# A change to a kernel

A Trainium2 kernel in Tile. Each change is traced through the code before it is run; then its result is given, and at the end why.

## The inputs

From the reference program:

~~~python
D_MODEL = 1024
BATCH = 1
SEQ = 512
DEPTH = 2
HEAD_DIM = 64
N_Q_HEADS = 8
N_KV_HEADS = 2
GQA_GROUP = N_Q_HEADS // N_KV_HEADS
WINDOW = 128
ROPE_THETA = 10000.0
RET_HEADS = 4
RET_QK_DIM = 128
RET_V_DIM = 2 * RET_QK_DIM
RET_CHUNK = 128
RET_THETA = 10000.0
D_FF = 4 * D_MODEL
EPS = 1e-6
ATT_Q = N_Q_HEADS * HEAD_DIM
ATT_KV = N_KV_HEADS * HEAD_DIM
RET_QK = RET_HEADS * RET_QK_DIM
RET_V = RET_HEADS * RET_V_DIM
SPLIT_SIZES = (ATT_Q, ATT_KV, ATT_KV, RET_QK, RET_QK, RET_V, RET_V, D_MODEL, D_MODEL)
W_IN = sum(SPLIT_SIZES)
SPLIT_POINTS = tuple(int(v) for v in np.cumsum(SPLIT_SIZES)[:-1])
kernel_name = "hybrid_swa_sink_retention_gated"
_drawn_inputs = setup_inputs
def setup_inputs(seed: int = 0) -> dict:
    key = jax.random.key(seed)
    ks = jax.random.split(key, 12)
    f32 = jnp.float32
    def nrm(k, shape, fan_in):
        return jax.random.normal(k, shape, f32) * (fan_in ** -0.5)
    return {
        "x": jax.random.normal(ks[0], (BATCH, SEQ, D_MODEL), f32),
        "g_mix": 1.0 + 0.05 * jax.random.normal(ks[1], (DEPTH, D_MODEL), f32),
        "w_in": nrm(ks[2], (DEPTH, D_MODEL, W_IN), D_MODEL),
        "sinks": 0.5 * jax.random.normal(ks[3], (DEPTH, N_Q_HEADS), f32),
        "w_a": nrm(ks[4], (DEPTH, ATT_Q, D_MODEL), ATT_Q),
        "w_b": nrm(ks[5], (DEPTH, RET_V, D_MODEL), RET_V),
        "w_out": nrm(ks[6], (DEPTH, D_MODEL, D_MODEL), D_MODEL),
        "g_mlp": 1.0 + 0.05 * jax.random.normal(ks[7], (DEPTH, D_MODEL), f32),
        "w_up": nrm(ks[8], (DEPTH, D_MODEL, D_FF), D_MODEL),
        "w_down": nrm(ks[9], (DEPTH, D_FF, D_MODEL), D_FF),
        "g_final": 1.0 + 0.05 * jax.random.normal(ks[10], (D_MODEL,), f32),
    }
def setup_inputs(seed=0):
    import zlib
    import numpy as np
    out = dict(_drawn_inputs(seed))
    spreads = {}
    factors = {'sinks': 7.584}
    for name, (base, spread) in spreads.items():
        noise = np.random.default_rng([zlib.crc32(name.encode()), seed]).standard_normal(out[name].shape)
        drawn = base * np.exp(spread * noise) if base else spread * noise
        out[name] = __import__('jax').numpy.asarray(drawn.astype(out[name].dtype))
    for name, factor in factors.items():
        out[name] = (out[name] * factor).astype(out[name].dtype)
    return out
~~~

## The kernel

This version passes the check below. Parts that the changes do not touch are left out, as marked.

~~~python
from contextlib import ExitStack
from functools import partial
import numpy as np
import concourse.bass as bass
import concourse.tile as tile
from concourse import mybir
from concourse._compat import with_exitstack
from concourse.masks import make_identity
F32 = mybir.dt.float32
F32R = mybir.dt.float32r
AF = mybir.ActivationFunctionType
ALU = mybir.AluOpType
AX = mybir.AxisListType
PSUM = bass.MemoryType.PSUM
P = 128
T = 512
D = 1024
KD = D // P
DEPTH = 2
# ... lines 20 to 22 left out
N_KV = 2
RET_HEADS = 4
RET_QK = 128
RET_V = 256
D_FF = 4096
# ... lines 28 to 34 left out
O_RV = O_RK + RET_HEADS * RET_QK
O_RG = O_RV + RET_HEADS * RET_V
O_GA = O_RG + RET_HEADS * RET_V
O_GB = O_GA + D
N_IN = 46
UNIT = 1024
WARM = 10
PACE = 0.8
DEEP = 3
DELAY = 2
# ... lines 45 to 61 stand in the diff
            order += plain("w_up", 4)
        elif what == "pair":
# ... lines 64 to 73 stand in the diff
    for q in range(3):
        for i in range(4):
            seq += [("down", q, i), ("pair", q + 1, i)]
    return seq + [("last", 3, 0)]
def wide(chunk):
    return FIRST_WIDE <= chunk < LAST_WIDE
class Slots:
    def __init__(self, tiles):
        self.free = [[(t, i) for i in range(4)] for t in tiles]
    def one(self):
        part = [f for f in self.free if 0 < len(f) < 4]
        f = min(part, key=len) if part else next(f for f in self.free if f)
        return f.pop(0)
    def four(self):
        i = next(i for i, f in enumerate(self.free) if len(f) == 4)
        got, self.free[i] = self.free[i], []
        return got[0][0], got
    def give(self, *slots):
        for s in slots:
            own = [f for f in self.free if f and f[0][0] is s[0]]
            if own:
                own[0].append(s)
            else:
                next(f for f in self.free if not f).append(s)
def view(slot):
    return slot[0][:, slot[1], :]
@with_exitstack
def decoder(ctx, tc, xT, x_first, w_in, w_a, w_b, w_out, w_up, w_down, tables, decay, band, triangles, g_last, out):
    nc = tc.nc
    weights = {"w_in": w_in, "w_a": w_a, "w_b": w_b, "w_out": w_out, "w_up": w_up, "w_down": w_down}
    const = ctx.enter_context(tc.tile_pool(name="const", bufs=1))
    wpool = ctx.enter_context(tc.tile_pool(name="wpool", bufs=3))
    tmp = ctx.enter_context(tc.tile_pool(name="tmp", bufs=6))
    small = ctx.enter_context(tc.tile_pool(name="small", bufs=6))
    dram = ctx.enter_context(tc.tile_pool(name="dram", bufs=1, space=bass.MemoryType.DRAM))
    ps_mm = ctx.enter_context(tc.tile_pool(name="ps_mm", bufs=5, space=PSUM))
    ps_aux = ctx.enter_context(tc.tile_pool(name="ps_aux", bufs=3, space=PSUM))
# ... lines 111 to 113 left out
        return tmp.tile([P, T], F32, tag="t", name=name)
    def big(name, dtype=F32):
        return tmp.tile([P, 2, T], dtype, tag="big", name=name, bufs=7)
    def bank(pool, name):
        return pool.tile([P, T], F32, tag=pool.name, name=name)
    n_gain, n_sink = 2 * DEPTH * KD, DEPTH * N_Q
    little_x = const.tile([P, P + KD * T], F32, name="x")
    gain = little_x[:, P - n_gain : P]
    sink = little_x[:, P - n_gain - n_sink : P - n_gain]
    eps, half, keep = (little_x[:, a : a + n] for a, n in ((0, 1), (8, N_KV), (16, P // 2)))
    keep = keep.bitcast(mybir.dt.uint8)
# ... lines 125 to 131 stand in the diff
        return (slice(0, UNIT // 2), slice(UNIT // 2, UNIT)) if i < 3 else (slice(0, UNIT),)
    last_low = []
    def raw_tile():
        return wpool.tile([P, UNIT], F32, tag="raw", name="raw")
    x_next = [1]
    def load_x():
        k = x_next[0]
        x_next[0] += 1
        nc.sync.dma_start(x[:, k, :], xT[:, k, :])
    def load_until(n):
        while state["loaded"] < min(n, len(order)):
            i = state["loaded"]
            layer, name, j = order[i][:3]
# ... lines 145 to 154 left out
    LEFT, RIGHT = slice(0, UNIT // 2), slice(UNIT // 2, UNIT)
    park = {at: dram.tile([P, 4, T], F32, name="park_%s_%d" % at) for at in PARKED}
    def is_parked(i):
        return order[i][1] == "pair" and (order[i][4], order[i][2]) in park
    def load_part(i):
        layer, _, j, part, src = order[i]
        one, two = (weights[src][layer, j + a] for a in range(2))
# ... lines 162 to 173 left out
        elif part == 1:
            raws[i] = big("raw2").rearrange("p a t -> p (a t)")
            nc.sync.dma_start(raws[i][:, RIGHT], one[:, RIGHT])
    def raws_ahead(layer, src, j):
        two = [big("ahead").rearrange("p a t -> p (a t)") for _ in range(2)]
        for b, w in enumerate(two):
            nc.sync.dma_start(w, weights[src][layer, j + b])
        return two
    def sums_ahead(src, j, two):
# ... lines 183 to 188 left out
        for n, part in enumerate((s1, w1[:, LEFT], w2[:, RIGHT], w1[:, RIGHT])):
# ... lines 190 to 203 left out
    def split_until(n):
        while state["split"] < min(n, len(order)):
            i = state["split"]
            load_until(i + 3)
            paired = order[i][1] == "pair"
# ... lines 209 to 219 left out
                    wpool.tile([P, UNIT + P], F32R, tag=n, name=n)[:, a : a + UNIT] for n, a in zip(("hi", "lo"), first)
# ... lines 221 to 244 left out
    for _ in range(WARM):
# ... lines 246 to 256 left out
    def products(ps, pairs, start, stop, resume=False):
# ... lines 258 to 263 left out
    def split(hi, lo, src, scale=None):
        if scale is None:
            nc.scalar.activation(hi, src, AF.Copy)
            nc.vector.tensor_tensor(lo, src, f32(hi), ALU.subtract)
        else:
            nc.scalar.activation(hi, src, AF.Copy, scale=scale)
            nc.vector.scalar_tensor_tensor(lo, src, scale, f32(hi), ALU.mult, ALU.subtract)
# ... lines 271 to 292 left out
    def chunk(name, layer, moving, evacuate, rate=1.0):
        hi, lo = unit(name, layer)
        n = len(moving)
        ps = bank(ps_mm, "mm")
        pairs = [((hi[:, k * P : (k + 1) * P], lo[:, k * P : (k + 1) * P]), moving[k]) for k in range(n)]
        advance(rate)
        products(ps, pairs[: n // 2], True, False)
        advance(rate)
        products(ps, pairs[n // 2 :], False, True)
        evacuate(ps)
    def group(name, layer, moving, evacuates, meanwhile=None):
        banks = [bank(ps_mm, "mm") for _ in range(4)]
        for u in range(4):
            hi, lo = unit(name, layer)
            for j in range(2):
                k = 2 * u + j
                for c, ps in enumerate(banks):
                    cols = slice(j * T + c * P, j * T + (c + 1) * P)
                    products(ps, [((hi[:, cols], lo[:, cols]), moving[k])], k == 0, k == KD - 1)
            if meanwhile and u in meanwhile:
                meanwhile[u]()
        return [partial(evacuate, ps) for ps, evacuate in zip(banks, evacuates)]
    def all_of(steps):
        for step in steps:
            step()
    def two_chunks(name, layer, moving, evacuates, meanwhile=None):
        banks = [bank(ps_mm, "mm") for _ in range(2)]
        for u in range(2):
            hi, lo = unit(name, layer)
            for j in range(4):
                k = 4 * u + j
                for c, ps in enumerate(banks):
                    cols = slice((2 * j + c) * P, (2 * j + c + 1) * P)
                    products(ps, [((hi[:, cols], lo[:, cols]), moving[k])], k == 0, k == KD - 1)
            if meanwhile:
                with tc.issue_after(last_low[0]):
                    meanwhile.pop(0)()
        for ps, evacuate in zip(banks, evacuates):
            evacuate(ps)
# ... lines 332 to 338 left out
    def sum_parts(acc, folded=True):
# ... lines 340 to 350 left out
    def inverse_rms_apart(both, n, dest):
# ... lines 352 to 355 left out
        for b in range(NB):
            rows, cols = slice(32 * b, 32 * b + 32), slice(b * P, (b + 1) * P)
# ... lines 358 to 362 left out
    def inverse_rms_halved(both, n, dest):
# ... lines 364 to 368 left out
        for rows, cols in sides:
            nc.scalar.activation(own[rows, :], ps[rows, cols], AF.Sqrt, bias=eps[rows, :], scale=1.0 / n)
        nc.vector.reciprocal(own, own)
        for rows, cols in sides:
            for there, _ in sides:
                nc.scalar.activation(dest[there, cols], own[rows, :], AF.Copy)
    def inverse_rms(both, n, dest):
# ... lines 376 to 381 left out
    def scaled_input(k, which):
        split(*xs[k], x[:, k, :], gain[:, which * KD + k : which * KD + k + 1])
    def squared_input(k, which):
        if k == 0:
            acc_of[which] = tmp.tile([P, T], F32, tag="acc", name="acc", bufs=1)
        square_sum(acc_of[which], x[:, k, :], k == 0)
# ... lines 388 to 398 left out
        two = []
# ... lines 400 to 410 left out
    def end(layer, uT):
        homes.extend(slots.four()[0] for _ in range(4))
# ... lines 413 to 415 left out
        two = [big("x0") for _ in range(2)]
# ... lines 417 to 424 left out
        def multiply(ps, k, b, weights, start, stop, resume=False, at=slice(0, T)):
            hi, lo = weights
            cols, rows = slice((k % 2) * T + at.start, (k % 2) * T + at.stop), slice(b * P, (b + 1) * P)
# ... lines 428 to 442 left out
        ahead = seeded(*steps[0])
# ... lines 444 to 449 left out
        for i, (b, at) in enumerate(steps):
            ps = ahead
            if i + 1 < len(steps):
                ahead = seeded(*steps[i + 1])
# ... lines 454 to 473 left out
    def layer_body(layer):
        g_mix, g_mlp = 2 * layer, 2 * layer + 1
# ... lines 476 to 478 left out
        def forms_home():
            t = slots.four()
            form = t[0].rearrange("p a (b t) -> p (a b) t", t=H).rearrange("p (j k s) t -> p j k s t", k=2, s=2)
            return t, form
        def sum_input(by_form, b, ks):
            (b11, b12), (b21, b22) = ((t[:, :, :H], t[:, :, H:]) for t in b)
            f = [big("sums").rearrange("p a (b t) -> p (a b) t", t=H) for _ in range(2)]
            t1, t2, t3, t4 = f[0][:, 0:2, :], f[0][:, 2:4, :], f[1][:, 0:2, :], f[1][:, 2:4, :]
            def parts_of_forms(j):
                t = by_form[2 * (j // 2) + ks // 2]
                return [t[:, :, :, s, :] for s in range(2)]
            nc.vector.tensor_tensor(t1, b12, b11, ALU.subtract)
            nc.vector.tensor_tensor(t2, b22, t1, ALU.subtract)
            split(*parts_of_forms(0), f[0].rearrange("p (j k) t -> p j k t", k=2))
            nc.vector.tensor_tensor(t3, b22, b12, ALU.subtract)
            nc.vector.tensor_tensor(t4, b21, t2, ALU.subtract)
            split(*parts_of_forms(2), f[1].rearrange("p (j k) t -> p j k t", k=2))
# ... lines 496 to 502 left out
        def form_of(by_form):
            return lambda j: [by_form[2 * (j // 2) + k // 2][:, j % 2, k % 2, :, :] for k in range(4)]
# ... lines 505 to 508 left out
        def narrow_pair(pool, step, form, block, put):
            def multiply(ps, weights, left, moving, start=True):
                hi, lo = weights
                cols = [slice((0 if left else 4 * P) + k * P, (0 if left else 4 * P) + (k + 1) * P) for k in range(4)]
                pairs = [((hi[:, c], lo[:, c]), m if isinstance(m, tuple) else (m[:, 0, :], m[:, 1, :])) for c, m in zip(cols, moving)]
                products(ps, pairs, start, True, not start)
            b, a, e = (bank(pool, "mm")[:, :H] for _ in range(3))
            eu, z = temp("eu"), big("z")
            part = unit("pair", layer)
            multiply(a, part, True, block(0, 0))
            ins = nc.scalar.activation(b, a, AF.Copy).ins
            step(ins)
            multiply(e, part, False, form(0))
            ins = nc.scalar.activation(eu[:, :H], e, AF.Copy).ins
            step(ins)
            part = unit("pair", layer)
            multiply(b, part, True, form(1), False)
            ins = nc.scalar.activation(eu[:, H:], b, AF.Copy).ins
            step(ins)
            multiply(a, part, False, block(1, 0), False)
            step(put(0, FIRST, a, z).ins)
            part = unit("pair", layer)
            multiply(b, part, True, form(2), False)
            ins = nc.vector.tensor_tensor(z[:, 1, SECOND], b, eu[:, :H], ALU.add).ins
            step(ins)
            multiply(e, part, False, block(1, 1), False)
            ins = nc.vector.tensor_tensor(z[:, 0, SECOND], e, eu[:, H:], ALU.add).ins
            step(ins)
            part = unit("pair", layer)
            multiply(b, part, True, form(3), False)
            put(slice(0, 2), SECOND, z[:, :, SECOND], z)
            put(1, FIRST, b, z)
            return z
# ... lines 542 to 599 left out
        def turn_v():
# ... lines 601 to 604 left out
            for g in range(N_KV):
                own, other = slice(64 * g, 64 * g + 64), slice(64 - 64 * g, 128 - 64 * g)
                src = pt.rearrange("p (b e) -> p b e", e=P)[:, :, own]
                both = v_both[g].rearrange("p (b e) -> p b e", e=P)
# ... lines 609 to 612 left out
        def put_q(c):
            def put(ps):
# ... lines 615 to 636 left out
        def attention():
# ... lines 638 to 640 left out
            def transposed(n, c, two):
# ... lines 642 to 651 left out
                if n > 0:
                    for i in range(2):
                        both = two[:, i, :].rearrange("p (g b q) -> p g b q", b=2, q=P)
# ... lines 655 to 659 left out
            def weighted(n):
                at = slice(n * P, (n + 1) * P)
                both = big("whole")
                rest, whole = both[:, 0, :], both[:, 1, :]
                for g in range(N_KV):
# ... lines 665 to 667 left out
                    for kb in kbs:
                        b = n - 1 + kb
                        cols = slice(b * P, (b + 1) * P)
# ... lines 671 to 676 left out
            for n in range(NB):
# ... lines 678 to 680 left out
                for c in range(4):
                    col = layer * N_Q + 2 * c
                    ps = bank(ps_aux, "score")
                    for g in range(N_KV):
                        if n == 0:
                            both = ps[:, 2 * g * P : 2 * (g + 1) * P].rearrange("p (a k) -> p a k", a=2)
# ... lines 687 to 745 left out
        def gate(dest):
            def put(ps):
# ... lines 748 to 751 left out
        def put_gate(c):
            def put(ps):
# ... lines 754 to 759 left out
        def put_ret(box, h):
            def put(ps):
# ... lines 762 to 767 left out
        def qk(h, rate=1.0, between=lambda: None):
            chunk("w_in", layer, xs, put_ret(rk, h), rate)
            between()
            chunk("w_in", layer, xs, put_ret(rq, h), rate)
        rv = {}
        def values(pair, between=lambda: None):
            banks = [bank(ps_mm, "rv") for _ in range(NB)]
            for u in range(4):
                hi, lo = unit("w_in", layer)
                for j in range(2):
                    k = 2 * u + j
                    cols = slice(j * T, (j + 1) * T)
# ... lines 780 to 791 left out
        rg, rg_next, rg_tiles = {}, {}, {}
        def put_rg(i):
            def put(ps):
# ... lines 795 to 810 left out
        class Head:
            def __init__(self, h):
                self.h = h
            def scores(self, js):
                h = self.h
                if js[0] == 0:
                    self.dm = tmp.tile([P, T], F32, tag="acc", name="dm", bufs=1)
                    nc.sync.dma_start(self.dm, decay[:, h, :])
                    self.s = [[slots.one() for _ in range(3)] for _ in range(2)]
                (qh_, ql_), (kh_, kl_) = ([view(s) for s in box[h]] for box in (rq, rk))
                for j in js:
                    n = T - j * P
                    ps = bank(ps_aux, "ret")
                    rows = slice(j * P, (j + 1) * P)
                    s = temp("s")
                    (tile_h, at_h), (tile_l, at_l) = rq[h]
                    if j == NB - 1 and tile_h is tile_l and at_l > at_h:
                        both = tile_h[:, at_h : at_l + 1 : at_l - at_h, j * P :]
                        nc.tensor.matmul(ps[:, : 2 * P], kh_[:, rows], both, start=True, stop=True)
# ... lines 830 to 834 left out
                        nc.vector.tensor_tensor(s[:, :P], s[:, :P], self.dm[:, :P], ALU.mult)
                    else:
                        pairs = [((kh_[:, rows], kl_[:, rows]), (qh_[:, j * P :], ql_[:, j * P :]))]
                        products(ps[:, :n], pairs, True, True)
                        nc.vector.tensor_tensor(s[:, :n], ps[:, :n], self.dm[:, :n], ALU.mult)
                    split(at(self.s, 0, j), at(self.s, 1, j), s[:, :n])
                if js[-1] == NB - 1:
                    slots.give(*rq.pop(h), *rk.pop(h))
                    self.rr, self.sq = [], []
            def outputs(self, e):
                h = self.h
                ps = bank(ps_aux, "r")
                cols = slice((h % 2) * RET_V + e * P, (h % 2) * RET_V + (e + 1) * P)
                for j in range(NB):
                    vhi, vlo = (view(s) for s in rv[h // 2, j])
                    parts = [at(self.s, part, j) for part in range(2)]
                    if j < NB - 1:
                        products(ps[:, j * P :], [((vhi[:, cols], vlo[:, cols]), parts)], j == 0, j == NB - 2)
                last = bank(ps_aux, "last")
                both = view(self.s[0][2])[:, T // 2 :]
                nc.tensor.matmul(last[:, : 2 * P], vhi[:, cols], both, start=True, stop=True)
                nc.tensor.matmul(last[:, :P], vlo[:, cols], both[:, :P], start=False, stop=True, skip_group_check=True)
                if e == 0:
                    self.both = big("rr")
                r = self.both[:, e, :]
                nc.scalar.activation(r, ps, AF.Copy)
                for a in range(2):
                    nc.vector.tensor_tensor(r[:, T - P :], r[:, T - P :], last[:, a * P : (a + 1) * P], ALU.add)
                q = temp("sq")
                nc.scalar.activation(q, r, AF.Square)
                self.rr.append(r)
                self.sq.append(q)
                if e == 1:
                    slots.give(*self.s[0], *self.s[1])
                    if h % 2:
                        for j in range(NB):
                            slots.give(*rv.pop((h // 2, j)))
                    nc.vector.tensor_tensor(q, self.sq[0], q, ALU.add)
# ... lines 873 to 887 stand in the diff
            for head in two:
                for js in ((0, 1), (2, 3)):
                    head.scores(js)
                    yield
            two[0].outputs(0)
            yield
            two[0].outputs(1)
            yield
            two[1].outputs(0)
# ... lines 897 to 907 left out
            while 4 * pair + 3 not in rg:
# ... lines 909 to 912 left out
            for i in (pair, pair + 2):
                homes_r[i] = forms_home()
                by_form_r[i] = homes_r[i][1]
            sum_input(by_form_r, [rg_tiles[2 * pair], rg_tiles[2 * pair + 1]], 2 * pair)
        homes_r, by_form_r = [None] * 4, [None] * 4
        qk(0, PACE)
        for i in range(4):
            chunk("w_in", layer, xs, put_rg(i), PACE)
        to_load, to_sum = [(layer, *at) for at in PARKED], []
        def load_ahead():
            if to_load:
                to_sum.append((*to_load[0][1:], raws_ahead(*to_load.pop(0))))
# ... lines 925 to 928 left out
        with tc.issue_after(last_exp[0]):
            for hs in (slice(0, T // 2), slice(T // 2, T)):
# ... lines 931 to 933 left out
        def ahead():
            if to_sum:
                with tc.issue_after(last_low[0]):
                    sums_ahead(*to_sum.pop(0))
            load_ahead()
        qk(1, between=ahead)
        values(0, ahead)
        aT = [(a_h[:, c, :], a_l[:, c, :]) for c in range(4)]
        for u in range(4):
            hi, lo = unit("w_a", layer)
            for j in range(2):
                c = 2 * u + j
                ps = bank(ps_mm, "mm")
                pairs = []
                for k in range(4):
                    cols = slice(k * 256 + j * P, k * 256 + (j + 1) * P)
                    pairs.append(((hi[:, cols], lo[:, cols]), aT[k]))
                products(ps, pairs, True, True)
                nc.vector.tensor_tensor(mixed[c], mixed[c], ps, ALU.mult)
            if u != 2:
                ahead()
# ... lines 955 to 961 stand in the diff
        background.append(retention(1))
        for i in range(4, 8):
            chunk("w_in", layer, xs, put_rg(i), 1.25)
        gates, gate_tiles, fresh = [], [], []
        def put_aside(c):
            def put(ps):
                if c % 2 == 0:
                    fresh[:] = [big("gb")]
                gate(fresh[0][:, c % 2, :])(ps)
                if c % 2:
                    nc.sync.dma_start(aside[:, c - 1 : c + 1, :], fresh[0])
            return put
        for c in range(KD):
            chunk("w_in", layer, xs, put_aside(c), 1.25)
        drain()
        old_input()
        def gate_tile():
            c = len(gates)
            two = big("gate")
            nc.sync.dma_start(two, aside[:, c : c + 2, :])
            gate_tiles.append(two)
            gates.extend(two[:, j, :] for j in range(2))
        ms = {}
        def split_mixed(c, m):
            hi, lo = slots.one(), slots.one()
            split(view(hi), view(lo), m)
            ms[CROSSED[c]] = (hi, lo)
        def put_mixed(c):
            def put(ps):
                m = gates[c]
                nc.vector.tensor_tensor(m, ps, m, ALU.mult)
                nc.vector.tensor_tensor(m, m, mixed[CROSSED[c]], ALU.add)
                split_mixed(c, m)
            return put
        rT = [tuple(view(s) for s in ret[k]) for k in range(KD)]
        delayed = []
        def delayed_step():
            turn = iter(range(6))
            def step(ins):
                now = next(turn)
                if now in (2, 4) and delayed:
                    with tc.issue_after(ins):
                        delayed.pop(0)()
            return step
        def mixed_pair(c):
            gate_tile()
# ... lines 1008 to 1020 stand in the diff
        for t, _ in homes_r:
            slots.give(*t[1])
# ... lines 1023 to 1029 stand in the diff
        for k in range(KD):
            slots.give(*ret.pop(k))
        homes_m[1::2] = [forms_home() for _ in range(2)]
        by_form_m[:] = [h[1] for h in homes_m]
        sum_input(by_form_m, gate_tiles[2:], 2)
        source = xT if layer == 0 else spill
        for c in range(KD):
            nc.sync.dma_start(x[:, c, :], source[:, c, :])
        new_input()
        def next_input(c):
            scaled_input(c, g_mlp)
            squared_input(c, g_mlp)
        def put_x(c):
            def put(ps):
                nc.vector.tensor_tensor(x[:, c, :], x[:, c, :], ps, ALU.add)
                delayed.append(partial(next_input, c))
            return put
        def add_to_x(c):
            def put(i, at, src, z):
                own = x[:, c + i, at] if isinstance(i, int) else x[:, c : c + 2, at]
                return nc.vector.tensor_tensor(own, own, src, ALU.add)
            return put
        mT = [tuple(view(s) for s in ms[k]) for k in range(KD)]
        def block_m(half, tokens):
            at = slice(tokens * H, tokens * H + H)
            return [tuple(m[:, at] for m in mT[k]) for k in range(4 * half, 4 * half + 4)]
        two_chunks("w_out", layer, [mT[k] for k in CROSSED], [put_x(c) for c in range(2)])
        for c in range(2, KD, 2):
            pool = ps_mm if c == 4 else ps_aux
            narrow_pair(pool, delayed_step(), form_of(by_form_m), block_m, add_to_x(c))
            delayed.extend(partial(next_input, c + i) for i in range(2))
        all_of(delayed)
        for k in range(KD):
            slots.give(*ms.pop(k))
        for t, _ in homes_m:
            slots.give(*t[1])
        def positive(i, at, src, z):
            factor = rms_mlp.value[:, at]
            if not isinstance(i, int):
                factor = factor.unsqueeze(1).broadcast_to([P, 2, H])
            return nc.vector.scalar_tensor_tensor(z[:, i, at], src, 0.0, factor, ALU.max, ALU.mult)
        homes_x = [forms_home() for _ in range(4)]
# ... lines 1072 to 1078 stand in the diff
            nc.vector.scalar_tensor_tensor(t, ps, 0.0, rms_mlp.value, ALU.max, ALU.mult)
            nc.scalar.activation(t, t, AF.Square)
            hi, lo = slots.one(), slots.one()
            split(view(hi), view(lo), t)
            up[0].append((view(hi), view(lo)))
            up_slots[0].extend((hi, lo))
        def up_home():
            if any(len(f) == 4 for f in slots.free):
                t, own = slots.four()
                return t[:, 0:2, :], t[:, 2:4, :], own
            return big("uhi", F32R), big("ulo", F32R), []
        def wide_pair(first, close, pool, step):
            def multiply(ps, weights, left, moving, start=True):
                hi, lo = weights
                more = {} if start else {"skip_group_check": True}
                both = ps.rearrange("p (s t) -> p s t", t=H)
                for k, m in enumerate(moving):
                    c = slice((0 if left else 4 * P) + k * P, (0 if left else 4 * P) + (k + 1) * P)
                    nc.tensor.matmul(both, hi[:, c], m, start=start and k == 0, stop=False, **more)
                    nc.tensor.matmul(ps[:, :H], lo[:, c], m[:, 0, :], start=False, stop=k == 3 and start, **more)
            def join(dest, ps):
                side = temp("side")[:, :H]
                nc.scalar.activation(side, ps[:, H:], AF.Copy)
                nc.vector.tensor_tensor(dest, ps[:, :H], side, ALU.add)
            def join_copied(dest, ps, u):
                nc.vector.tensor_tensor(u[:, :H], u[:, :H], u[:, H:], ALU.add)
                nc.vector.tensor_tensor(u[:, :H], u[:, :H], ps[:, H:], ALU.add)
                nc.vector.tensor_tensor(dest, ps[:, :H], u[:, :H], ALU.add)
            b, a, e = (bank(pool, "mm") for _ in range(3))
            eu, bu, z = temp("eu"), temp("bu"), big("z")
# ... lines 1109 to 1122 left out
            join(z[:, 0, :H], a)
# ... lines 1124 to 1126 left out
            join_copied(z[:, 1, H:], b, eu)
            step(ins)
            multiply(e, part, False, block(1, 1), False)
            join_copied(z[:, 0, H:], e, bu)
# ... lines 1131 to 1133 left out
            for half in (1, 0):
                at = slice(half * H, half * H + H)
                if half == 0:
                    join(z[:, 1, at], b)
                factor = rms_mlp.value[:, at].unsqueeze(1).broadcast_to([P, 2, H])
                nc.vector.scalar_tensor_tensor(z[:, :, at], z[:, :, at], 0.0, factor, ALU.max, ALU.mult)
            return z
        def pair(q, i, late):
            c = 8 * q + 2 * i
            pool = ps_aux if i % 2 == 0 else ps_mm
            turn = iter(range(7))
            def step(ins):
                now = next(turn)
                while late and now == BETWEEN[4 - len(late)]:
                    with tc.issue_after(ins), tc.issue_after(last_low[0]):
                        late.pop(0)()
            z = wide_pair(c == FIRST_WIDE + 2, i == 0 and q > 1, pool, step) if wide(c) else narrow_pair(pool, step, form, block, positive)
            all_of(late)
            late.clear()
            hi, lo, own = up_home()
            for i in range(2):
                nc.scalar.activation(z[:, i, :], z[:, i, :], AF.Square)
# ... lines 1156 to 1166 stand in the diff
                if last:
                    scaled_input(c, g_mix + 2)
                    squared_input(c, g_mix + 2)
                    nc.sync.dma_start(spill[:, c, :], x[:, c, :])
            return put
        def first_hooks():
            def at1():
                rms_mlp.finish()
                sum_input(by_form, scaled_pair(2, g_mlp), 2)
            return {0: lambda: (rms_mlp.prepare(), sum_input(by_form, scaled_pair(0, g_mlp), 0)), 1: at1}
        turning = []
        for what, q, i in mlp_sequence():
            if what == "first":
                late = group("w_up", layer, xs, [put_up] * 4, first_hooks())
            elif what == "pair":
                pair(q, i, late)
                if (q, i) == (3, 3):
                    old_input()
                    for t, _ in homes_x:
                        slots.give(*t[1])
            elif what == "down":
                if (layer, q, i) == (DEPTH - 1, 2, 2):
                    turning = turns(0)
                two_chunks("w_down", layer, up[q], [put_down(2 * i), put_down(2 * i + 1)], turning)
                if i == 3:
                    slots.give(*up_slots[q])
# ... lines 1193 to 1223 stand in the diff
    split_until(1)
    for u in (2, 3):
        for k in (2 * u - 3, 2 * u - 2):
            scaled_input(k, 0)
        split_until(u)
    for k in range(5, KD):
        scaled_input(k, 0)
    for layer in range(DEPTH):
        layer_body(layer)
def _by_chunk(w, cols):
    return w[:, cols].reshape(-1, P, len(cols)).transpose(1, 0, 2)
def _units_group(w, cols):
    t = _by_chunk(w, cols)
    return [t[:, 2 * u : 2 * u + 2].reshape(P, UNIT) for u in range(4)]
def _units_twos(w):
    units = []
    for i in range(0, w.shape[1], 2 * P):
        t = _by_chunk(w, np.arange(i, i + 2 * P))
        units += [t[:, 4 * u : 4 * u + 4].reshape(P, UNIT) for u in range(2)]
    return units
def _units_chunks(w, cols):
    n = UNIT // (w.shape[0] // P)
    return [_by_chunk(w, cols[i : i + n]).reshape(P, UNIT) for i in range(0, len(cols), n)]
def _w_in_units(w):
# ... lines 1248 to 1254 left out
    def pairs(o, h):
        return np.concatenate([o + h * RET_QK + 2 * r(64) + s for s in range(2)])
    def qk(h):
        return _units_chunks(w, pairs(O_RK, h)) + _units_chunks(w, pairs(O_RQ, h))
    units = _units_group(w, np.concatenate([head_k, head_v, heads_q[0], heads_q[1]]))
    units += _units_chunks(w, heads_q[2]) + _units_chunks(w, heads_q[3])
    units += _units_chunks(w, O_GA + r(D))
    units += qk(0)
    units += _units_chunks(w, O_RG + r(T))
    units += qk(1)
    units += _units_group(w, O_RV + r(T))
    units += qk(2) + qk(3)
    units += _units_group(w, O_RV + T + r(T))
    units += _units_chunks(w, O_RG + T + r(T))
    units += _units_chunks(w, O_GB + _crossed(r(D)))
    return units
def _crossed(cols):
    return cols.reshape(KD, P)[list(CROSSED)].reshape(-1)
def _swapped(u):
    return np.concatenate([u[:, UNIT // 2 :], u[:, : UNIT // 2]], 1)
def _out_units(w):
    r = np.arange
    units = _units_twos(w[_crossed(r(D))][:, : 2 * P])
# ... lines 1278 to 1285 stand in the diff
        units.append(np.concatenate([u[:, UNIT // 2 :], u[:, : UNIT // 2]], 1) if i % 2 else u)
    return units
def _down_units(w, last):
    units = []
    for q in range(4):
        rows = w[q * D : (q + 1) * D]
        if q < 3:
            units += _units_twos(rows)
        elif last:
            units += _units_group(rows, np.arange(T)) + _units_group(rows, T + np.arange(T))
        else:
            units += _half_grouped(rows)
# ... lines 1298 to 1305 stand in the diff
    f = np.float32
    pos = np.arange(T, dtype=f)
    inv = np.power(10000.0, -np.arange(32) / 32).astype(f)
    ang = pos[None, :] * np.tile(inv, 4)[:, None]
    sign = np.where(np.arange(P) < 64, f(-1), f(1))[:, None]
    steps = np.append(np.arange(63, dtype=f) * (f(1) / f(63)), f(1))
    theta = f(1.0) / np.power(10000.0, steps.astype(np.float64)).astype(f)
    ang_r = pos[None, :] * np.tile(theta, 2)[:, None]
    rotary = np.stack([np.cos(ang), sign * np.sin(ang), np.cos(ang_r), sign * np.sin(ang_r)], 1).astype(f)
    log_g = np.log(1.0 - 2.0 ** (-5.0 - np.arange(RET_HEADS)))
# ... lines 1316 to 1320 left out
    before = np.arange(P)[None, :] < np.arange(P)[:, None]
    triangles = np.concatenate([before, ~before], 1).astype(np.uint8)
    return rotary, decay, band, triangles
def _laid_out(x, g_mix, w_in, sinks, w_a, w_b, w_out, g_mlp, w_up, w_down, g_final):
    r = np.arange
    turned = r(D).reshape(2, 4, 4, 32).transpose(0, 2, 1, 3).reshape(-1)
    x, w_out = (m[:, :, turned] for m in (x, w_out))
    g_mix, w_in, g_mlp, w_up = (m[:, turned] for m in (g_mix, w_in, g_mlp, w_up))
    w_down = w_down.copy()
    w_down[:, : 3 * D] = w_down[:, : 3 * D, turned]
    w_down[: DEPTH - 1, 3 * D :] = w_down[: DEPTH - 1, 3 * D :, turned]
    wa_rows = np.concatenate([(4 * g + c) * HEAD_DIM + r(HEAD_DIM) for c in range(4) for g in range(2)])
    rotary, decay, band, triangles = _tables()
    gains = np.stack([g for l in range(DEPTH) for g in (g_mix[l], g_mlp[l])])
    heads = np.array([4 * g + c for c in range(4) for g in range(2)])
    xT = np.ascontiguousarray(x[0].T.reshape(KD, P, T).transpose(1, 0, 2))
    gains = gains.reshape(-1, P).T
    sinks = np.broadcast_to(sinks[:, heads].reshape(1, -1), (P, DEPTH * N_Q))
    return {
# ... lines 1340 to 1342 left out
        "w_a": _stack(w_a, lambda w: _units_chunks(w[wa_rows], r(D))),
        "w_b": _stack(w_b, _ret_units),
        "w_out": _stack(w_out, _out_units),
        "w_up": _stack(w_up, _up_units),
        "w_down": np.ascontiguousarray(np.stack([np.stack(_down_units(m, l == DEPTH - 1)) for l, m in enumerate(w_down)])),
# ... lines 1348 to 1351 left out
        "g_last": np.ascontiguousarray(np.broadcast_to(g_final, (P, D))),
# ... lines 1353 to 1368 left out
~~~

## The check

Each version is built for the chip and then run in the instruction-level simulator with its race detector on. The run must end, and the outputs must be finite and agree with the reference within bounds. A version can fail by a data race, a semaphore race, a deadlock, NaN or inf, wrong values, a read of memory that it has not written, or a refusal by the build. The simulator fills memory that was never written with NaN and refuses most reads of bytes that still belong to an earlier tile. Tile gives a tile its slot at its first write; tiles of one tag take their slots in the order in which the code first writes them, while other ready work may be reordered; a deadlock over slots is found when the kernel is built.

## Change 1, to the kernel above

~~~diff
--- before.py
+++ after.py
@@ -45,17 +45,16 @@
 ASIDE = 48
 FIRST_WIDE, LAST_WIDE = 6, 32
 BETWEEN = (0, 2, 4, 5)
-FIRST_LATE = 4
-PARKED = (("w_b", 0), ("w_b", 2), ("w_out", 6), ("w_up", 4), ("w_up", 6))
+PARKED = (("w_b", 0), ("w_b", 2), ("w_b", 4), ("w_out", 6), ("w_up", 4), ("w_up", 6))
 H = T // 2
 CROSSED = (0, 1, 4, 5, 2, 3, 6, 7)
-def unit_order(last):
+def unit_order():
     def plain(name, *at):
         return [(name, i) for i in range(*at)]
     def pairs(src, *firsts):
         return [("pair", j, part, src) for j in firsts for part in range(4)]
     order = plain("w_in", 26) + plain("w_a", 4) + plain("w_in", 26, 46)
-    order += pairs("w_b", 0, 2) + plain("w_b", 4, 8)
+    order += pairs("w_b", 0, 2, 4) + plain("w_b", 6, 8)
     order += plain("w_out", 2) + pairs("w_out", 2, 4, 6)
     for what, q, i in mlp_sequence():
         if what == "first":
@@ -64,10 +63,8 @@
             order += pairs("w_up", 8 * q + 2 * i)
         elif what == "down":
             order += plain("w_down", 8 * q + 2 * i, 8 * q + 2 * i + 2)
-        elif last:
+        else:
             order += plain("w_down", 8 * q, 8 * q + 8)
-        else:
-            order += plain("w_down", 8 * q, 8 * q + FIRST_LATE) + pairs("w_down", *range(8 * q + FIRST_LATE, 8 * q + 8, 2))
     return order
 def mlp_sequence():
     seq = [("first", 0, 0), ("pair", 0, 2), ("pair", 0, 3)]
@@ -125,7 +122,7 @@
     x = little_x[:, P:].rearrange("p (k t) -> p k t", t=T)
     slots = Slots([const.tile([P, 4, T], F32R, name=f"r{i}") for i in range(14)])
     spill, aside = (dram.tile([P, KD, T], F32, name=n) for n in ("spill", "aside"))
-    order = [(layer, *u) for layer in range(DEPTH) for u in unit_order(layer == DEPTH - 1)]
+    order = [(layer, *u) for layer in range(DEPTH) for u in unit_order()]
     raws, parts, homes = {}, {}, []
     state = {"next": 0, "loaded": 0, "split": 0}
     def halves(i):
@@ -873,15 +870,15 @@
                     self.parts = sum_parts(q)
             def norm(self):
                 self.inv = temp("inv")
-                (inverse_rms if self.h == 3 else inverse_rms_apart)(self.parts, RET_V, self.inv)
+                (inverse_rms_halved if self.h == 3 else inverse_rms_apart)(self.parts, RET_V, self.inv)
             def finish(self):
                 h = self.h
+                two = rg_tiles[h]
+                nc.vector.tensor_tensor(two, two, self.inv.unsqueeze(1).broadcast_to([P, 2, T]), ALU.mult)
+                nc.vector.tensor_tensor(two, self.both, two, ALU.mult)
                 for e in range(2):
-                    z = rg.pop(2 * h + e)
-                    nc.vector.tensor_tensor(z, z, self.inv, ALU.mult)
-                    nc.vector.tensor_tensor(z, self.rr[e], z, ALU.mult)
                     hi, lo = slots.one(), slots.one()
-                    split(view(hi), view(lo), z)
+                    split(view(hi), view(lo), rg.pop(2 * h + e))
                     ret[2 * h + e] = (hi, lo)
         def retention(pair):
             two = [Head(2 * pair), Head(2 * pair + 1)]
@@ -955,7 +952,7 @@
         for t in a_t:
             slots.give(*t[1])
         background.append(retention(0))
-        qk(2)
+        qk(2, between=ahead)
         qk(3)
         values(1)
         drain()
@@ -1008,13 +1005,13 @@
             two, own = gate_tiles[c // 2], CROSSED[c]
             def put(i, at, src, z):
                 return nc.vector.tensor_tensor(two[:, i, at], two[:, i, at], src, ALU.mult)
-            narrow_pair(ps_aux if c == 0 else ps_mm, delayed_step(), form_of(by_form_r), block_r, put)
+            narrow_pair(ps_mm if c == 2 else ps_aux, delayed_step(), form_of(by_form_r), block_r, put)
             nc.vector.tensor_tensor(two, two, x[:, own : own + 2, :], ALU.add)
             delayed.extend(partial(split_mixed, c + i, gates[c + i]) for i in range(2))
         def block_r(half, tokens):
             at = slice(tokens * H, tokens * H + H)
             return [tuple(m[:, at] for m in rT[CROSSED[k]]) for k in range(4 * half, 4 * half + 4)]
-        for c in (0, 2):
+        for c in (0, 2, 4):
             mixed_pair(c)
         all_of(delayed)
         delayed.clear()
@@ -1023,7 +1020,7 @@
         homes_m = [forms_home(), None, forms_home(), None]
         by_form_m = [h and h[1] for h in homes_m]
         sum_input(by_form_m, gate_tiles[:2], 0)
-        for c in range(4, KD):
+        for c in range(6, KD):
             if c % 2 == 0:
                 gate_tile()
             chunk("w_b", layer, rT, put_mixed(c))
@@ -1072,7 +1069,6 @@
         by_form = [h[1] for h in homes_x]
         form = form_of(by_form)
         up = [[] for _ in range(4)]
-        last_up = []
         up_slots = [[] for _ in range(4)]
         def put_up(ps):
             t = temp("up")
@@ -1156,11 +1152,6 @@
                 split(hi[:, i, :], lo[:, i, :], z[:, i, :])
                 up[q].append((hi[:, i, :], lo[:, i, :]))
             up_slots[q].extend(own)
-            if q == 3 and layer < DEPTH - 1:
-                if c < D_FF // P - 2:
-                    nc.sync.dma_start(aside[:, c - 24 : c - 22, :], z)
-                else:
-                    last_up.append(z)
         def put_down(c, last=False):
             def put(ps):
                 nc.vector.tensor_tensor(x[:, c, :], x[:, c, :], ps, ALU.add)
@@ -1193,31 +1184,10 @@
             elif layer == DEPTH - 1:
                 end(layer, up[q])
             else:
-                delayed.clear()
-                homes_u = [forms_home() for _ in range(4)]
-                by_form_u = [h[1] for h in homes_u]
-                def again(k):
-                    two = big("again")
-                    nc.sync.dma_start(two, aside[:, k : k + 2, :])
-                    return two
-                sum_input(by_form_u, [again(0), again(4)], 0)
-                sum_input(by_form_u, [again(2), last_up[0]], 2)
                 new_input()
                 all_of(group("w_down", layer, up[q], [put_down(c, True) for c in range(4)]))
-                def block_u(half, tokens):
-                    at = slice(tokens * H, tokens * H + H)
-                    return [tuple(m[:, at] for m in up[q][k]) for k in range(4 * half, 4 * half + 4)]
-                def finish_x(c):
-                    scaled_input(c, g_mix + 2)
-                    squared_input(c, g_mix + 2)
-                    nc.sync.dma_start(spill[:, c, :], x[:, c, :])
-                for c in range(FIRST_LATE, KD, 2):
-                    narrow_pair(ps_aux if c % 4 else ps_mm, delayed_step(), form_of(by_form_u), block_u, add_to_x(c))
-                    delayed.extend(partial(finish_x, c + i) for i in range(2))
-                all_of(delayed)
-                delayed.clear()
-                for t, _ in homes_u:
-                    slots.give(*t[1])
+                for c in range(4, KD):
+                    chunk("w_down", layer, up[q], put_down(c, True))
                 slots.give(*up_slots[q])
     new_input()
     scaled_input(0, 0)
@@ -1278,8 +1248,8 @@
     return units + [_swapped(u) if i % 2 else u for i, u in enumerate(_units_chunks(w, 2 * P + r(D - 2 * P)))]
 def _ret_units(w):
     cols = _crossed(np.arange(D))
-    paired = _units_chunks(w[cols], cols[:T])
-    return [_swapped(u) if i % 2 else u for i, u in enumerate(paired)] + _units_chunks(w, cols[T:])
+    paired = _units_chunks(w[cols], cols[: 6 * P])
+    return [_swapped(u) if i % 2 else u for i, u in enumerate(paired)] + _units_chunks(w, cols[6 * P :])
 def _up_units(w):
     units = _units_group(w, np.arange(T))
     for i, u in enumerate(_units_chunks(w, np.arange(T, D_FF))):
@@ -1298,8 +1268,7 @@
     return units
 def _half_grouped(w):
     r = np.arange
-    paired = _units_chunks(w, r(FIRST_LATE * P, D))
-    return _units_group(w, r(T)) + [_swapped(u) if i % 2 else u for i, u in enumerate(paired)]
+    return _units_group(w, r(T)) + _units_chunks(w, T + r(T))
 def _stack(w, of):
     return np.ascontiguousarray(np.stack([np.stack(of(m)) for m in w]))
 def _tables():
~~~

### Trace

1. The hunks, in order.
   - Constants: `FIRST_LATE` goes; `PARKED` gains `("w_b", 4)`, so one more DRAM tile `park_w_b_4`.
   - `unit_order`: `w_b` becomes pairs 0, 2, 4 plus plain 6, 7; layer 0's last `w_down` quarter becomes 8 plain units.
   - `norm`: head 3 takes `inverse_rms_halved`. `finish`: two `[P, 2, T]` multiplies in place on `rg_tiles[h]`.
   - `qk(2, between=ahead)`: one more call of `ahead`, tag `big`.
   - `mixed_pair`: runs for c = 0, 2, 4; pools ps_aux, ps_mm, ps_aux. The `w_b` chunk loop starts at 6.
   - `last_up`, the copy of z to `aside`, `homes_u`, `again`, `block_u` and `finish_x` go; four `chunk` calls replace two narrow pairs.
   - `_ret_units` and `_half_grouped`: host layout follows.

2. Does the unit order match its consumers? For `w_b`, `mixed_pair` calls `unit("pair", layer)` four times per pair, 12 in all, and `pairs("w_b", 0, 2, 4)` gives 12. The plain units 6 and 7 meet `range(6, KD)`. In layer 0's last quarter, `group` takes 4 units and `range(4, KD)` takes 4, against `plain("w_down", 24, 32)`. The last layer already had 8 plain units. `unit_order()` has one printed caller, and it changed. The printed uses of `FIRST_LATE` are all in removed lines. The counts agree.

3. Does host layout agree for `w_b`? A unit is one column chunk, since `n = 1024 // 8 = 128`. `paired` has crossed rows, columns `cols[: 6 * P]`, giving units 0 to 5, with odd units swapped. Pair c = 4 therefore holds output chunks `CROSSED[4], CROSSED[5]` = 2, 3, second unit swapped as for c = 0 and 2. `block_r` reads `rT[CROSSED[k]]`, matching crossed rows. Units 6 and 7 are `_units_chunks(w, cols[6 * P :])`, rows in natural order, and `chunk` gives `rT` in natural order. The layout agrees.

4. Does layer 0's last `w_down` agree? `_half_grouped` gives 4 grouped units over columns 0 to 511 and 4 chunks over `T + r(T)`, natural rows, unswapped. `chunk("w_down", layer, up[q], ...)` walks `up[3][0..7]` in natural order, as `group` does. The column permutation stays: `w_down[: DEPTH - 1, 3 * D :]` is turned, and x is turned. `put_down(c, True)` adds to x, forms the next layer's scaled input and square sum, and stores to `spill`, the same work as `add_to_x` and `finish_x` together. `new_input()` still precedes all of it. All eight c reach `spill`: 0 to 3 in the group, 4 to 7 in the chunks.

5. Is anything removed still needed? `delayed.clear()` went. `delayed` is created inside `layer_body`; after the `w_out` phase `all_of(delayed)` runs the rest, and nothing later in the layer uses `delayed_step`. The next layer makes a new list. `last_up` and `again` are read only by removed lines. `aside` is then written only by `put_aside`, and read only by `gate_tile`. No reader lost its writer.

6. Does the third `mixed_pair` read the right data? For c = 4, `gate_tile()` sees `len(gates)` = 4 and loads `aside[:, 4:6, :]`, written by `put_aside(5)`. `own` = 2, so `x[:, 2 : 4, :]` is added; `put_mixed` would have added `mixed[2]` and `mixed[3]`. The line giving `mixed` its home is left out, but for c = 2 the passing version adds `x[:, 4:6, :]` where the chunk form has `mixed[4]`, `mixed[5]`, so the same equivalence applies. `put` covers the halves: (0, FIRST), both at SECOND, (1, FIRST). The split of chunks 4 and 5 runs in `all_of(delayed)`, so `ms[2]` and `ms[3]` exist before `mT`. For c = 6, `len(gates)` is 6. `gate_tiles[:2]` and `gate_tiles[2:]` still name the same tiles.

7. Do slots suffice? There are 14 tiles. During the pairs `ret` holds 16 slots (4 tiles), `homes_r` 4 tiles, and `ms` now reaches 12 slots instead of 8. That is 11 tiles if packed, and `one()` prefers partly used tiles. `homes_r` returns before `homes_m` asks for two whole tiles. Afterwards `ms` ends at 16 as before. In the last quarter four tiles fewer are asked for.

8. Can the `big` tag, 7 buffers, lock up? In the pairs the first writes run g0, z0, g1, z1, g2, z2, then two "sums", then g3. With z released at its last read, g0, g1, g2 and two sums make 5, and g0 and g1 end with that `sum_input`. No tile waits for a later one. In `qk(2)`, the sixth raw pair may be loaded in the last `ahead` of `w_a`, held through the first chunk of `qk(2)`, and consumed in `between()`. At rate 1.0, if each `advance` is one step, retention(0) has made only score steps by then, which take no `big`. Even if an "rr" were taken earlier, two `rg_tiles`, two raws, two rr and the table tile `tab` make 7, which still fits; the body of `sums_ahead` is partly left out. This call has no next pair to load beside it.

9. Is every parked tile written? One `ahead` sums at most one pair and loads at most one. Enough calls for five pairs, whatever `values` makes of its hook, plus one more are enough for six. The order follows `PARKED`, and the sixth falls inside layer's `qk(2)`, while the first consumer, the `w_b` units, comes after 50 plain units. `is_parked` compares `(order[i][4], order[i][2])` = `("w_b", 4)`, the key of `park`. Thus the DRAM tile is written in code order before its reads. `tc.issue_after(last_low[0])` points to an already traced instruction, so by itself, slot waits apart, it makes no cycle.

10. Are the new operands of `finish` legal and the same bytes? `sum_input` reads `rg_tiles[2 * pair]` after the old code had multiplied `rg.pop(2 * h + e)`, so those views lie in `rg_tiles[h]`, shape `[P, 2, T]`. `self.both` holds both `r`. The broadcast form `unsqueeze(1).broadcast_to` stands already in `positive`. All operands are SBUF fp32 starting at partition 0, so the Trainium skill's hazard of two VectorE inputs starting in different quadrants does not arise. The split then reads the multiplied views.

11. Is `inverse_rms_halved` sound for head 3? The visible part writes `own[rows, :]` for each side, takes a reciprocal, and copies to `dest[there, cols]` for every side and half, so with two halves `dest` is complete. Its signature matches, and bias `eps[rows, :]` follows the rows. Its matmul lines and whether it wants folded parts are left out. Its parameter is `both`, as in the two other variants, and those take `self.parts`.

12. PSUM: c = 0 and 4 take three ps_aux banks, c = 2 three of five ps_mm banks. `narrow_pair` opens each bank with its own start matmul; `multiply(b, ..., False)` after the copy adds onto bits that the a/e matmul sequence must leave set in b. Correction to the last clause: b is first written by `nc.scalar.activation(b, a, AF.Copy)`, and the Trainium skill says such writes change no `has_written` bits. The result depends on bits left by earlier matmuls in that bank's columns 0 to 255. Does ps_aux for c = 4 have them set? Its earlier user is pair c = 0, with three banks a, b, e: a and e get starts on columns 0 to 255 and b accumulates. The start of each clears its own bank and sets those columns; b's were set by the retention users of ps_aux or the warm-up, since c = 0 already worked there. Between c = 0 and c = 4 no ps_aux user is printed, so all three retain set bits. For c = 2 ps_mm follows full-width chunks. For the first `w_out` pair on ps_aux the preceding user is now c = 4, which leaves the same columns set. Head 3's norm is earlier and may use a ps_aux bank with narrower starts; its lines are left out.

13. Weighing: orders, layouts, counts, slots and parked tiles agree. The riskiest new accesses are b's seeded bank after `inverse_rms_halved` and the third pair on ps_aux; the latter closes with `multiply(b, part, True, form(3), False)`, and its multiplies leave columns 0 to 255 set. No failure follows from the printed lines, so a pass is forecast.

Verdict before the run: it passes the check (chance of passing: 77 in 100).

### Result

The version passed the check. It also gave the right result on a Trainium2 chip.

## Why change 1 passed

A near version deadlocked:

~~~text
DeadlockException: Deadlock detected!
Tile raw_6461 (needed by I-6462, InstDMACopy from kernel.py::173) is waiting for a slot of tag 'raw' (without tag= or offset=, a tile's tag is its name) of pool 'wpool' (bufs=3); all of that tag's slots are held by raw_6300, raw_6302, raw_6459.
Tile sums_6360 (needed by I-6365, InstTensorTensor from kernel.py::493) is waiting for a slot of tag 'big' of pool 'tmp' (bufs=7); all of that tag's slots are held by again_6355, again_6357, raw2_6330, sums_6359, uhi_6170, ulo_6171, z_6246.
Tile dm_8449 (needed by I-8450, InstDMACopy from kernel.py::818) is waiting for a slot of tag 'acc' of pool 'tmp' (bufs=1); all of that tag's slots are held by acc_6444.
[cut]
~~~

From that version to this one (the hunks that bear on the fault; 8 others are left out):

~~~diff
--- before.py
+++ after.py
@@ -46,9 +46,8 @@
 FIRST_WIDE, LAST_WIDE = 6, 32
 BETWEEN = (0, 2, 4, 5)
-FIRST_LATE = 2
-PARKED = (("w_b", 0), ("w_b", 2), ("w_out", 6), ("w_up", 4), ("w_up", 6))
+PARKED = (("w_b", 0), ("w_b", 2), ("w_b", 4), ("w_out", 6), ("w_up", 4), ("w_up", 6))
 H = T // 2
 CROSSED = (0, 1, 4, 5, 2, 3, 6, 7)
-def unit_order(last):
+def unit_order():
     def plain(name, *at):
         return [(name, i) for i in range(*at)]
@@ -65,8 +64,6 @@
         elif what == "down":
             order += plain("w_down", 8 * q + 2 * i, 8 * q + 2 * i + 2)
-        elif last:
+        else:
             order += plain("w_down", 8 * q, 8 * q + 8)
-        else:
-            order += plain("w_down", 8 * q, 8 * q + FIRST_LATE) + pairs("w_down", *range(8 * q + FIRST_LATE, 8 * q + 8, 2))
     return order
 def mlp_sequence():
@@ -1073,5 +1070,4 @@
         form = form_of(by_form)
         up = [[] for _ in range(4)]
-        last_up = []
         up_slots = [[] for _ in range(4)]
         def put_up(ps):
@@ -1157,9 +1153,4 @@
                 up[q].append((hi[:, i, :], lo[:, i, :]))
             up_slots[q].extend(own)
-            if q == 3 and layer < DEPTH - 1:
-                if c < D_FF // P - 2:
-                    nc.sync.dma_start(aside[:, c - 24 : c - 22, :], z)
-                else:
-                    last_up.append(z)
         def put_down(c, last=False):
             def put(ps):
@@ -1194,29 +1185,8 @@
                 end(layer, up[q])
             else:
-                delayed.clear()
-                homes_u = [forms_home() for _ in range(4)]
-                by_form_u = [h[1] for h in homes_u]
-                def again(k):
-                    two = big("again")
-                    nc.sync.dma_start(two, aside[:, k : k + 2, :])
-                    return two
-                sum_input(by_form_u, [again(0), again(4)], 0)
-                sum_input(by_form_u, [again(2), last_up[0]], 2)
                 new_input()
-                two_chunks("w_down", layer, up[q], [put_down(c, True) for c in range(2)])
-                def block_u(half, tokens):
-                    at = slice(tokens * H, tokens * H + H)
-                    return [tuple(m[:, at] for m in up[q][k]) for k in range(4 * half, 4 * half + 4)]
-                def finish_x(c):
-                    scaled_input(c, g_mix + 2)
-                    squared_input(c, g_mix + 2)
-                    nc.sync.dma_start(spill[:, c, :], x[:, c, :])
-                for c in range(FIRST_LATE, KD, 2):
-                    narrow_pair(ps_aux if c % 4 else ps_mm, delayed_step(), form_of(by_form_u), block_u, add_to_x(c))
-                    delayed.extend(partial(finish_x, c + i) for i in range(2))
-                all_of(delayed)
-                delayed.clear()
-                for t, _ in homes_u:
-                    slots.give(*t[1])
+                all_of(group("w_down", layer, up[q], [put_down(c, True) for c in range(4)]))
+                for c in range(4, KD):
+                    chunk("w_down", layer, up[q], put_down(c, True))
                 slots.give(*up_slots[q])
     new_input()
@@ -1299,6 +1269,5 @@
 def _half_grouped(w):
     r = np.arange
-    paired = _units_chunks(w, r(FIRST_LATE * P, D))
-    return _units_twos(w[:, : 2 * P]) + [_swapped(u) if i % 2 else u for i, u in enumerate(paired)]
+    return _units_group(w, r(T)) + _units_chunks(w, T + r(T))
 def _stack(w, of):
     return np.ascontiguousarray(np.stack([np.stack(of(m)) for m in w]))
~~~

The message reports waits on three tags, `raw`, `big` and `acc`; the one that the printed lines account for is `big` (7 buffers), at layer 0's last `w_down` quarter. All seven are held: `again_6355`, `again_6357`, `raw2_6330`, `sums_6359`, `uhi_6170`, `ulo_6171`, `z_6246`. `sums_6360` needs an eighth.

The differing lines supply all but `uhi` and `ulo`, and the eighth as well. `sum_input(by_form_u, [again(0), again(4)], 0)` takes two `again` tiles and two `sums`. `z_6246` is likely the tile kept by `last_up.append(z)`. `uhi` and `ulo` carry up-projection parts until the last `w_down` products. `raw2` is the lookahead load of a pair's part 1: with `FIRST_LATE = 2` that part is only the fourth unit of the quarter. In the kernel before the change, `FIRST_LATE = 4` put it sixth, which likely kept `raw2` out of this count.

The new version makes the quarter `order += plain("w_down", 8 * q, 8 * q + 8)`, run by `group` and `chunk("w_down", layer, up[q], put_down(c, True))`. There, `again`, the late `sums`, the retained `z` and the late pair's `raw2` no longer occur. The deciding rule, from the code and the message: tiles of one tag share `bufs` slots, and one held by a later reader cannot be reused. The replacement is also numerically right: `_half_grouped` gives natural, unswapped units, matching `up[q]`.

The trace in hindsight. The forecast was right. Steps 2 to 4 decided it: unit counts, crossed layouts and the `spill` stores all agree on recount. One clause is false: step 12 says that `narrow_pair` opens each bank with its own start matmul, but b gets none, as the rest of that step says.

What is missing is the removed block's pressure on `big`: step 7 counted only the slot tiles of the last quarter, and step 8 counted `big` only in the `w_b` pairs and `qk(2)`.

Steps 8 and 9 rested on left-out bodies of `sums_ahead`, `values` and the loading lines. Step 11 rested on the left-out matmuls of `inverse_rms_halved`, and step 12 on left-out users of ps_aux. The passed check settles deadlock, at the build, and in the simulator the bits under b for that run; the right result on the chip settles the values there.

To carry over. When a pair schedule with prefetched raws is added or removed, count every live tile of the shared tag at its form-building step: lookahead raws, retained outputs and fallback homes included, against `bufs`.
